# A change to a kernel

A Trainium2 kernel in raw Bass. Each change is traced through the code before it is run; then its result is given, and at the end why.

## The inputs

From the reference program:

~~~python
D_MODEL = 2048
BATCH = 1
SEQ = 256
DEPTH = 2
DEC_BATCH = 8
DEC_SEQ = 8
PAST_LEN = 256
PAGE_SIZE = 128
N_A_LAYERS = DEPTH // 2
N_B_LAYERS = DEPTH - N_A_LAYERS
POOL_WINDOWS = (2, 4, 8, 16)
N_POOL_GROUPS = len(POOL_WINDOWS)
POOL_GROUP_DIM = D_MODEL // N_POOL_GROUPS
POOL_BUF = max(POOL_WINDOWS) - 1
HEAD_DIM = 128
N_HEADS = D_MODEL // HEAD_DIM
N_KV_HEADS = 4
GQA_GROUP = N_HEADS // N_KV_HEADS
N_BRANCH = 3
CMP_BLOCK = 32
CMP_STRIDE = 16
CMP_HIDDEN = HEAD_DIM
SLC_BLOCK = 64
N_SELECT = 16
WINDOW = 512
WIN_QBLOCK = 128
SEL_QBLOCK = 16
N_BUCKETS = 32
MAX_DISTANCE = 128
D_FF = -(-8 * D_MODEL // (3 * 256)) * 256
RMS_EPS = 1e-6
SEL_BIG = 1e3
NEG_INF = -1e30
kernel_name = 'yoco_pool_nsa_decoder_step'
_drawn_inputs = setup_inputs
def setup_inputs(seed: int = 0) -> dict:
    key = jax.random.key(seed)
    ks = jax.random.split(key, 24)
    f32 = jnp.float32
    n_pages = PAST_LEN // PAGE_SIZE
    n_phys = -(-5 * DEC_BATCH * n_pages // 4)
    win_buf = min(WINDOW, PAST_LEN)
    qcols = N_HEADS * HEAD_DIM + N_BRANCH * N_HEADS
    kvcols = N_BRANCH * 2 * N_KV_HEADS * HEAD_DIM
    def nrm(k, shape, scale=1.0):
        return scale * jax.random.normal(k, shape, f32)
    perm = jax.random.permutation(ks[6], n_phys)
    page_table = perm[:DEC_BATCH * n_pages].reshape(DEC_BATCH, n_pages).astype(jnp.int32)
    return {
        'x_prompt': nrm(ks[0], (BATCH, SEQ, D_MODEL)),
        'x_sample': nrm(ks[1], (DEC_BATCH, DEC_SEQ, D_MODEL)),
        'state_pool': nrm(ks[2], (N_A_LAYERS, DEC_BATCH, POOL_BUF, D_MODEL)),
        'cache_cmp_kv': nrm(ks[3], (n_phys, PAGE_SIZE, 2, N_KV_HEADS, HEAD_DIM)),
        'cache_slc_kv': nrm(ks[4], (n_phys, PAGE_SIZE, 2, N_KV_HEADS, HEAD_DIM)),
        'state_win_kv': nrm(ks[5], (DEC_BATCH, win_buf, 2, N_KV_HEADS, HEAD_DIM)),
        'page_table': page_table,
        'norms': 1.0 + nrm(ks[7], (DEPTH, 4, D_MODEL), 0.05),
        'w_pool': nrm(ks[8], (N_A_LAYERS, N_POOL_GROUPS, POOL_GROUP_DIM, POOL_GROUP_DIM), POOL_GROUP_DIM ** -0.5),
        'pool_scale': 1.0 + nrm(ks[9], (N_A_LAYERS, D_MODEL), 0.1),
        'kv_norm': 1.0 + nrm(ks[10], (D_MODEL,), 0.05),
        'w_kv': nrm(ks[11], (D_MODEL, kvcols), D_MODEL ** -0.5),
        'cmp_pos': nrm(ks[12], (2, CMP_BLOCK, HEAD_DIM), 0.1),
        'cmp_w1': nrm(ks[13], (2, CMP_BLOCK, HEAD_DIM, CMP_HIDDEN), (CMP_BLOCK * HEAD_DIM) ** -0.5),
        'cmp_b1': nrm(ks[14], (2, CMP_HIDDEN), 0.01),
        'cmp_w2': nrm(ks[15], (2, CMP_HIDDEN, HEAD_DIM), CMP_HIDDEN ** -0.5),
        'w_q': nrm(ks[16], (N_B_LAYERS, D_MODEL, qcols), D_MODEL ** -0.5),
        'w_o': nrm(ks[17], (N_B_LAYERS, N_HEADS * HEAD_DIM, D_MODEL), (N_HEADS * HEAD_DIM) ** -0.5),
        'rel_bias': nrm(ks[18], (N_BUCKETS, N_HEADS), 0.2),
        'w_ffn_in': nrm(ks[19], (DEPTH, D_MODEL, 2 * D_FF), D_MODEL ** -0.5),
        'w_ffn_out': nrm(ks[20], (DEPTH, D_FF, D_MODEL), D_FF ** -0.5),
    }
def setup_inputs(seed=0):
    import zlib
    import numpy as np
    out = dict(_drawn_inputs(seed))
    spreads = {}
    factors = {'cmp_b1': 8.0}
    for name, (base, spread) in spreads.items():
        noise = np.random.default_rng([zlib.crc32(name.encode()), seed]).standard_normal(out[name].shape)
        drawn = base * np.exp(spread * noise) if base else spread * noise
        out[name] = __import__('jax').numpy.asarray(drawn.astype(out[name].dtype))
    for name, factor in factors.items():
        out[name] = (out[name] * factor).astype(out[name].dtype)
    return out
~~~

## The kernel

This version passes the check below. Parts that the changes do not touch are left out, as marked.

~~~python
from contextlib import ExitStack
import numpy as np
import concourse.bass as bass
from concourse import mybir
F32 = mybir.dt.float32
F32R = mybir.dt.float32r
I32 = mybir.dt.int32
ALU = mybir.AluOpType
ACT = mybir.ActivationFunctionType
AX = mybir.AxisListType
P = 128
D = 2048
KT = D // P
SEQ, DB, DS = 256, 8, 8
NS = DB * DS
NT = SEQ + NS
PAST = 256
# ... lines 18 to 23 left out
BUF = 15
# ... lines 25 to 27 left out
NG = 4
GC = KT // NG
NH, NKV, HD = 16, 4, 128
# ... lines 31 to 33 left out
CB, CS = 32, 16
NCMP = (PAST - CB) // CS + 1
NSUB = PAST // CS
NSEQ = NKV * NSUB
EPS = 1e-6
SCALE = HD ** -0.5
NEG = -1e30
NEW = NS
PW = KT * P
# ... lines 43 to 45 left out
P_KV = P_FFN0 + NQ * PER_Q
N_KVT = NBR * 2 * NKV
P_Q = P_KV + N_KVT
N_QT = NH + 1
P_WO = P_Q + N_QT
P_FFN1 = P_WO + KT
TOFF = KT - NG
C_ID, C_IM, C_HS, C_INV, C_RV = 0, 128, 192, 192 + 3 * 128, 192 + 3 * 128 + NG * NT
# ... lines 54 to 56 left out
NL = PAST + SEQ - P + DS
def plan_sbuf(nc):
    lo = (nc.sbuf_base + 31) // 32 * 32
# ... lines 60 to 64 left out
    used = {}
    def at(name, where, shape, dt=F32, off=None):
        n = int(np.prod(shape[1:])) * 4
        start = used.get(where, 0) if off is None else off
        used[where] = start + (n + 31) // 32 * 32
        return nc.alloc_sbuf_tensor_at(name, list(shape), dt, offset=region[where] + start)
    at.used = used
# ... lines 72 to 82 left out
def build(nc, x, st, gains, consts, onehot, rel, w_pool, w_in0, w_in1, w_out0, w_out1, w_kv, w_q, w_o, flips,
          cmp_data, cmp_w1, cmp_pos, cmp_b1, cmp_w2, slc_k, slc_kv, win_k, win_kv, pages,
          y_out, pool_p_out, pool_s_out, kv_out, win_out):
    at = plan_sbuf(nc)
    h = at("h", "H", [P, KT, NT])
    y = at("y", "Y", [P, KT, NT])
    qT = at("qT", "Y", [P, KT, NT], off=0)
# ... lines 90 to 92 left out
    N_SK = 2 * NKV
    CW = CS + NT
    kv_c = at("kv_c", "HID", [P, N_SK, NT], off=0)
    kv_sk = at("kv_sk", "HID", [P, NKV, CW], off=N_SK * NT * 4)
    kv_r = at("kv_r", "HID", [P, N_KVT - N_SK - NKV, NT], off=(N_SK * NT + NKV * CW) * 4)
    KV_END = (N_KVT * NT + NKV * CS) * 4
    stP = at("stP", "HID", [P, KT, BUF], off=KT * EXT * 4)
    bias_s = at("bias_s", "HID", [P, PAST + DS], off=KV_END)
    bias_n = at("bias_n", "HID", [P, 2 * DB - 1, DS])
    x_hi = at("x_hi", "X", [P, KT, NT], F32R)
    x_lo = at("x_lo", "X", [P, KT, NT], F32R)
# ... lines 104 to 113 left out
    rowsV = at("rowsV", "HID", [P, NP_ALL, CS, 32], off=0)
    stS = at("stS", "X", [P, KT, DB, BUF], off=2 * KT * NT * 4 - KT * DB * BUF * 4)
    w1V = at("w1V", "Z", [P, CB, P], off=0)
    sub1 = at("sub1", "Z", [P, DB * NKV, NSUB])
    brow = at("brow", "Z", [P, P])
# ... lines 119 to 129 stand in the diff
    pastK = at("pastK", "LO", [P, 2, NKV, PAST])
    biasP = at("biasP", "HI", [P, NH, SEQ], off=0)
    SW = 832
    sc = at("sc", "Z", [P, 3, SW], off=0)
    pT = at("pT", "Z", [P, 2, 1024])
    biasSC = at("biasSC", "Z", [P, NC4], off=CB * P * 4 + 2080)
# ... lines 136 to 151 left out
    trow = at("trow", "Z", [NH, NE], off=CB * P * 4)
    pos = at("pos", "S", [P, 2, CB])
    w2 = at("w2", "S", [P, 2, P])
    hcS = at("hcS", "S", [P, 2, DB * NKV * NCMP])
# ... lines 156 to 168 stand in the diff
    tot = at("tot", "S", [P, 3, 6])
    rec = at("rec", "S", [P, 3, 6])
    pgs = at("pgs", "S", [1, NP_ALL], I32)
    rt = at("rt", "S", [P, 8])
    rootT, rT = rt[:, 0:3], rt[:, 3:6]
    ident = cst[:, C_ID:C_ID + P]
    row_dram = nc.dram_tensor("bias_by_distance", (NH, NL), F32, kind="Internal").ap()
    bias_dram = nc.dram_tensor("bias_rows", (NH, P, NL), F32, kind="Internal").ap()
    ps = nc.alloc_psum_tensor("ps", [P, 8, 512], F32)
    STAT = 7
# ... lines 179 to 185 left out
    sem = nc.alloc_semaphore
    x_in, const_in, st_in = [sem("x_in%d" % n) for n in range(4)], sem("const_in"), sem("st_in")
    cmp_half = sem("cmp_half")
    inv_in, w1K_in, sqx_made, x_sum = sem("inv_in"), [sem("w1K_in0"), sem("w1K_in1")], sem("sqx_made"), sem("x_sum")
    gain_in, pos_in = sem("gain_in"), sem("pos_in")
    pages_in, cmpK_in = sem("pages_in"), [sem("cmpK_in0"), sem("cmpK_in1"), sem("cmpK_in2")]
    w1V_in, cmpV_in = sem("w1V_in"), [sem("cmpV_in0"), sem("cmpV_in1")]
# ... lines 193 to 199 stand in the diff
    bank_read = [sem("bank_read0"), sem("bank_read1")]
    hid_hi_made, hid_made, y_zero = sem("hid_hi_made"), sem("hid_made"), sem("y_zero")
    set_made, acc_made = sem("set_made"), sem("acc_made")
    sq_made, stat_made, root_made, r_made = (sem(n) for n in ("sq_made", "stat_made",
                                                                       "root_made", "r_made"))
    rb_made = sem("rb_made")
    yn_made, h_made, hacc_made, hg_made = sem("yn_made"), sem("h_made"), sem("hacc_made"), sem("hg_made")
    y_pool, y_dve = sem("y_pool"), sem("y_dve")
    xhi_made, x_made, x_used = sem("xhi_made"), sem("x_made"), sem("x_used")
    silu_made, sgr_made = sem("silu_made"), sem("sgr_made")
    st_set, ext_made, ext_saved = sem("st_set"), sem("ext_made"), sem("ext_saved")
    mix_made, mixhi_made, mix_ready = sem("mix_made"), sem("mixhi_made"), sem("mix_ready")
    cmp_sum, cmp_pre, cmp_hid, kc_sum, kc_made = (sem(n) for n in ("cmp_sum", "cmp_pre", "cmp_hid", "kc_sum",
                                                                   "kc_made"))
    crow_sum, crow_made, fold_made = sem("crow_sum"), sem("crow_made"), sem("fold_made")
    rowsPV_made, rowsPK_made = sem("rowsPV_made"), sem("rowsPK_made")
    brow_sum, brow_made, b1_sum, b1_made = sem("brow_sum"), sem("brow_made"), sem("b1_sum"), sem("b1_made")
    hgx_made = sem("hgx_made")
    tab_made, trow_sum, trow_made, mask_set, bias_made = (
        sem(n) for n in ("tab_made", "trow_sum", "trow_made", "mask_set", "bias_made"))
    vt_sum, vt_made, vcp_made = sem("vt_sum"), sem("vt_made"), sem("vcp_made")
    vcs_sum, vcs_made = sem("vcs_sum"), sem("vcs_made")
    g_sum, sig_made, gates_made = sem("g_sum"), sem("sig_made"), sem("gates_made")
    s_made, s_read, max_made, exp_made, rec_made, p_made = (sem(n) for n in ("s_made", "s_read", "max_made",
                                                                             "exp_made", "rec_made", "p_made"))
    t_made, pTa_made, pTb_made, o_made, ohi_made, o_read = (sem(n) for n in ("t_made", "pTa_made", "pTb_made",
                                                                             "o_made", "ohi_made", "o_read"))
    oN_sum, oN_made = sem("oN_sum"), sem("oN_made")
    qS_made = sem("qS_made")
    dve_chain, pool_chain = sem("dve_chain"), sem("pool_chain")
# ... lines 230 to 232 left out
    UNITS = NH + DB
# ... lines 234 to 239 left out
    def by_positions(t, g):
        t = t[:, g * GC:(g + 1) * GC, :] if t.shape[1] == KT else t
# ... lines 242 to 247 stand in the diff
    def place(u):
        return 3 * (u - NH) + 1 if u >= NH else 3 * (u // 2) + 2 * (u % 2)
    def c_rows(b):
        return slice(64 * (b % 2), 64 * (b % 2) + NC4)
# ... lines 252 to 254 left out
    KV_PARTS = (0, 3, 6, 8, 10, 12, 16, 20, 24)
# ... lines 256 to 269 left out
    def _(sp):
# ... lines 271 to 309 left out
        half = NP_ALL // 2
# ... lines 311 to 324 left out
        sp.wait_ge(cmp_sum, 1)
# ... lines 326 to 328 left out
        sp.dma_start(w1V[:, :, :], cmp_w1[1]).then_inc(w1V_in, 16)
# ... lines 330 to 339 left out
        for s in range(GC):
            across(P_KV, w_kv, s)
        with sp.Fori(2, N_KVT // 2) as i:
            for j in range(2):
# ... lines 344 to 350 stand in the diff
        sp.wait_ge(trow_out, 16 * (NH // 2))
        sp.dma_start(bias_s[:, :], bass.AP(t, DS - 1, [[P * NL, NH], [NL - 1, DS], [1, PAST + DS]])).then_inc(bias_s_in, 16)
# ... lines 353 to 365 stand in the diff
            for p in range(NPG):
                sp.dma_start(pastK[:, 0, :, p * PAGE:(p + 1) * PAGE], slc_k[page(b * NPG + p)]).then_inc(pastK_in, 16)
            sp.dma_start(pastK[:, 1, :, :], win_k[b]).then_inc(pastK_in, 16)
        def load_values(b):
            if b:
                sp.wait_ge(o_made, place(NH + b - 1) + 1)
# ... lines 372 to 378 stand in the diff
        load_keys(1)
        for b in range(1, DB):
            if b < DB - 1:
                load_keys(b + 1)
            if b == DB // 2:
                sp.wait_ge(s_made, place(PW // NT) + 1)
                sp.dma_start(w_rawY[:, :], w_o[1]).then_inc(raw_in[(P_WO + 1) % 2], 16)
        for i in range(2, KT):
            panel(P_WO + i, 0, w_o[i], PW)
            if i < DB + 2:
                lo, hi = KV_PARTS[i - 2], KV_PARTS[i - 1]
                sp.dma_start(kv_out[:, lo:hi, :], kv_tiles(lo, hi)).then_inc(rows_out, 16)
# ... lines 391 to 401 left out
    def _(act):
        A = nc.scalar.activation
        def hi_split(c, half, width=PW, src=None):
            slot = c % 2
            src = w_raw[:, slot, 0:width] if src is None else src
# ... lines 407 to 412 left out
        def squares(m, src, ready, after=lambda i: None):
# ... lines 414 to 421 left out
        def rms_root(m):
            act.wait_ge(stat_made, m + 1)
            dst, src = (rootT, third_sum(m)[:, :, 0]) if m % 2 else (root[:, :], ps[:, STAT, 0:NT])
# ... lines 425 to 427 left out
        def squares_pre(a, lo, hi):
            for i in range(lo, hi):
                if i >= 4:
                    act.wait_ge(hacc_made, (KT - 2) * a + i - 3)
                dst = sq[:, i % 2, :] if i >= 2 else (acc, r)[i][:, :]
                nc.scalar.square(dst, h[:, i, :]).then_inc(sq_made, 1)
        def gelu(n, c, dst):
            act.wait_ge(cmp_pre, n + 1)
            act.wait_ge(b1_made, c + 1)
            A(dst.rearrange("p (a s) -> p a s", s=NCMP), sub0[:, 0:dst.shape[1] // NCMP, 0:NCMP],
              ACT.Gelu_apprx_tanh, bias=b1e[:, c:c + 1]).then_inc(cmp_hid, 1)
# ... lines 439 to 553 left out
        hi_split(0, 0, src=w_rawX[:, :])
# ... lines 555 to 557 left out
        hi_split(1, 0, src=w_rawX[:, :])
# ... lines 559 to 585 left out
        ffn(P_FFN0, 3, PW, after=lambda: gelu(1, 1, hcS[:, 1, :]))
# ... lines 587 to 597 left out
        for i in range(KT):
            if i < KT - 1:
                act.wait_ge(x_used, i + 1)
            else:
# ... lines 602 to 628 stand in the diff
                act.wait_ge(rec_made, p - 2)
            s3 = p % 3
            for n, (lo, w) in enumerate(SPANS_S if is_sample(p) else SPANS_P):
                last = A(sc[:, s3, lo:lo + w], sc[:, s3, lo:lo + w], ACT.Exp, bias=neg[:, s3, n:n + 1],
                         accum_out=tot[:, s3, n:n + 1])
            last.then_inc(exp_made, 1)
        def copy_p(p):
# ... lines 636 to 638 left out
            nc.scalar.copy(pT[:, p % 2, 0:512], ps[:, 4, :]).then_inc(pTa_made, 1)
        def out_high(p):
            u, bank = unit(p), 6 + p % 2
            if u < NH:
                act.wait_ge(o_made, p + 1)
                nc.scalar.copy(x_hi[:, u, 0:SEQ], ps[:, bank, 0:SEQ]).then_inc(ohi_made, 1)
# ... lines 645 to 659 left out
        def hi_half(n):
            slot, part = P_WO % 2, slice(n * PW // 2, (n + 1) * PW // 2)
            if n == 0:
                act.wait_ge(raw_in[slot], 16 * (P_WO // 2 + 1))
                act.wait_ge(tile_made, tiles_before(P_WO - 1, 0))
# ... lines 665 to 668 left out
        for s in range(UNITS + 4):
# ... lines 670 to 673 left out
            if 2 <= s < UNITS + 2:
                copy_p(s - 2)
            if s < UNITS:
                exps(s)
# ... lines 678 to 683 stand in the diff
                out_rows(s - 3)
            if s == UNITS + 2:
                act.wait_ge(s_read, UNITS)
                hi_split(P_WO + 1, 0, src=w_rawY[:, :])
        sqrt_table()
        squares(5, y, lambda i: act.wait_ge(bank_read[(P_WO + i) % 2], (P_WO + i + TOFF) // 2 + 1),
# ... lines 690 to 694 left out
    def _(dve):
        V = nc.vector
        chain = [0]
        def link(ins):
            chain[0] += 1
            ins.then_inc(dve_chain, 1)
            dve.wait_ge(dve_chain, chain[0])
        def lo_split(c, half, width=PW, src=None):
            slot = c % 2
            src = w_raw[:, slot, 0:width] if src is None else src
            dve.wait_ge(hi_made, half * 2 + (c + 1))
            V.tensor_tensor(w_lo[:, slot, 0:width], src,
                            w_hi[:, slot, 0:width].bitcast(F32), ALU.subtract).then_inc(lo_made, 1)
# ... lines 708 to 721 left out
        def post_norm(a, m, g, c):
# ... lines 723 to 725 left out
            def add(i):
# ... lines 727 to 754 left out
        def last_norm(a, m, g):
# ... lines 756 to 758 left out
            def add(i):
# ... lines 760 to 762 left out
            for i in range(KT):
                j = mine.index(i) % 2 if i in mine else 0
                dst = t_add[j] if i in mine else y[:, i, :]
# ... lines 766 to 783 left out
        def inputs(g):
            c = slice(g * GC, (g + 1) * GC)
            src = hg_back if g == 3 else hg_front[:, c, :]
# ... lines 787 to 801 left out
        def window_sums(g, between=lambda n: None):
            w = 2 ** (g + 1)
            src, bufs = ext[:, g * GC:(g + 1) * GC, :], (winA, winB)
# ... lines 805 to 809 left out
            for n in range(g + 1):
                d, dst = 2 ** n, bufs[n % 2]
                lo = BUF - (w - 2 * d)
# ... lines 813 to 815 left out
                src = dst
# ... lines 817 to 826 left out
        def cmp_join(n, bank, nseq, pages_apart):
            dve.wait_ge(cmp_sum, n + 1)
            if n:
                dve.wait_ge(cmp_hid, n)
            if pages_apart:
                for dst, b_ in ((sub0, bank), (sub1, bank + 1)):
                    for p in range(NPG):
                        d_ = dst[:, :, :].rearrange("p (b h) s -> p b h s", h=NKV)[:, :, :, p * 8:p * 8 + 8]
                        s_ = ps[:, b_, :].rearrange("p (b g h s) -> p b g h s", b=DB, g=NPG, h=NKV)[:, :, p, :, :]
                        last = V.tensor_copy(d_, s_)
            else:
                V.tensor_copy(sub0[:, 0:nseq, :], ps[:, bank, 0:NSEQ].rearrange("p (v s) -> p v s", v=NKV))
                last = V.tensor_copy(sub1p[:, 0:nseq, :], ps[:, bank, P:P + NSEQ].rearrange("p (v s) -> p v s", v=NKV))
            link(last)
            s1 = sub1 if pages_apart else sub1p
            V.tensor_tensor(sub0[:, 0:nseq, 0:NCMP], sub0[:, 0:nseq, 0:NCMP], s1[:, 0:nseq, 1:NSUB],
                            ALU.add).then_inc(cmp_pre, 1)
# ... lines 844 to 859 left out
        lo_split(0, 0, src=w_rawX[:, :])
# ... lines 861 to 863 left out
        lo_split(1, 0, src=w_rawX[:, :])
# ... lines 865 to 887 left out
        def ffn(c, next_width, after=lambda: None):
# ... lines 889 to 948 left out
        def scaled(c, half, dst, bank=None):
            tile_wait(c, half)
            V.tensor_tensor(dst, ps[:, c % 2 if bank is None else bank, 0:NT], r[:, :], ALU.mult).then_inc(bank_read[c % 2], 1)
# ... lines 952 to 958 left out
        V.tensor_copy(trow[:, 0:NL], ps[0:NH, 6, 0:NL]).then_inc(trow_made, 1)
# ... lines 960 to 964 left out
        with dve.Fori(0, N_KVT // 2 - 1 - first_r) as i:
            for j in range(2):
                scaled(P_KV + 2 * first_r + j, i, kv_r[:, i * 2 + j, :])
                lo_split(P_KV + 2 * first_r + 2 + j, i)
        scaled(P_Q - 2, 0, kv_tile(N_KVT - 2))
        lo_split(P_Q, 0)
        for i in range(KT):
# ... lines 972 to 993 stand in the diff
                             rep(cst[:, C_IM:C_IM + NS], 3), ALU.mult))
# ... lines 995 to 1019 stand in the diff
            o = sc[:, s3, :]
            V.scalar_tensor_tensor(out=o[:, 16:272].rearrange("p (r k) -> p r k", r=2),
                                   in0=ps[:, a:a + 2, Q0:Q0 + P], scalar=SCALE,
                                   in1=rep(biasP[:, bias_at(u), P:SEQ], 2), op0=ALU.mult, op1=ALU.add)
            V.scalar_tensor_tensor(out=pick(o, 0, 272, 2, NCMP), in0=pick(ps[:, a, :], Q0 - NCMP, Q1 - Q0, 2, NCMP), scalar=SCALE,
                                   in1=biasC[:, :, bias_at(u), :], op0=ALU.mult, op1=ALU.add)
            link(V.scalar_tensor_tensor(out=o[:, 288:800].rearrange("p (r k) -> p r k", r=2),
                                        in0=ps[:, a:a + 2, Q1:Q1 + SEQ], scalar=SCALE,
                                        in1=rep(biasP[:, bias_at(u), :], 2), op0=ALU.mult, op1=ALU.add))
            V.tensor_reduce(pick(neg[:, s3, :], 0, 3, 2, 1)[:, :, 0], pick(o, 0, 272, 2, NCMP), AX.X, ALU.max,
                            negate=True).then_inc(s_read, 1)
            V.tensor_reduce(neg[:, s3, 1:3], o[:, 16:272].rearrange("p (r k) -> p r k", r=2), AX.X, ALU.max, negate=True)
# ... lines 1032 to 1038 stand in the diff
                dve.wait_ge(t_made, p - 2)
            o = sc[:, s3, :]
            two = ps[:, a:a + 2, :]
# ... lines 1042 to 1049 left out
            V.tensor_reduce(neg[:, s3, 0:1], o[:, 0:NC4], AX.X, ALU.max, negate=True).then_inc(s_read, 1)
            V.tensor_reduce(neg[:, s3, 1:3], ob, AX.X, ALU.max, negate=True).then_inc(max_made, 1)
        def recips(p):
            u, s3 = unit(p), p % 3
            dve.wait_ge(exp_made, p + 1)
            if p >= 3:
                dve.wait_ge(p_made, p - 2)
            n = 6 if u < NH else 3
            link(V.reciprocal(rec[:, s3, 0:n], tot[:, s3, 0:n]))
            if u < NH:
                V.tensor_tensor(rec[:, s3, :].rearrange("p (t r) -> p t r", t=2), rec[:, s3, :].rearrange("p (t r) -> p t r", t=2),
                                gP[:, :, :].rearrange("p t (r h) -> p t r h", h=NH)[:, :, :, u], ALU.mult).then_inc(rec_made, 1)
            else:
                V.tensor_tensor(rec[:, s3, 0:3], rec[:, s3, 0:3], gS[:, :, u - NH], ALU.mult).then_inc(rec_made, 1)
        def copy_p(p):
# ... lines 1065 to 1067 left out
            if is_sample(p):
                V.tensor_copy(pT[:, p % 2, 512:640], ps[:, 5, 0:P])
                rows = c_rows(unit(p) - NH)
                V.tensor_copy(pT[rows, p % 2, 768:896], ps[rows, 5, 256:384]).then_inc(pTb_made, 1)
            else:
                V.tensor_copy(pT[:, p % 2, 512:768], ps[:, 5, 0:256])
                V.tensor_copy(pT[0:NCMP, p % 2, 768:1024], ps[0:NCMP, 5, 256:512]).then_inc(pTb_made, 1)
        def out_low(p):
# ... lines 1076 to 1080 left out
            else:
                o = SEQ + (u - NH) * DS
                V.tensor_tensor(x_lo[:, :, o:o + DS], ps[:, bank, P:2 * P].rearrange("p (h i) -> p h i", h=NH),
                                x_hi[:, :, o:o + DS].bitcast(F32), ALU.subtract).then_inc(o_read, 1)
# ... lines 1085 to 1091 stand in the diff
            if s >= 4:
                out_low(s - 4)
            if s == UNITS:
                dve.wait_ge(s_made, UNITS)
                lo_split(P_WO, 0)
        dve.wait_ge(o_made, UNITS)
        lo_split(P_WO + 1, 0, src=w_rawY[:, :])
        dve.wait_ge(lo_made, P_WO + 2)
        for i in range(KT):
            dve.wait_ge(tile_made, P_WO + TOFF + i + 1)
            V.tensor_copy(y[:, i, :], ps[:, (P_WO + i) % 2, 0:NT]).then_inc(bank_read[(P_WO + i) % 2], 1)
# ... lines 1103 to 1108 left out
    def _(pool):
        G = nc.gpsimd
# ... lines 1111 to 1125 left out
        def ffn(m):
# ... lines 1127 to 1137 left out
            if m == 3:
                pool.wait_ge(cmp_pre, 2)
# ... lines 1140 to 1142 left out
        G.memset(epsc[:, :], EPS).then_inc(hid_made, 1)
        G.memset(ones[:, :], 1.0)
        G.memset(ext[:, :, 0:BUF], 0.0).then_inc(set_made, 1)
# ... lines 1146 to 1154 left out
        pool.dma_start(row_dram[:, :], trow[:, 0:NL]).then_inc(row_out, 16)
        pool.wait_ge(row_out, 16)
# ... lines 1157 to 1170 stand in the diff
        last.then_inc(qS_made, 1)
        for p in range(UNITS):
            s3 = p % 3
            pool.wait_ge(rec_made, p + 1)
            o, f = sc[:, s3, :], rec[:, s3, :]
            if not is_sample(p):
# ... lines 1177 to 1181 left out
                G.tensor_tensor(v, v, spread(f[:, 4:6], SEQ), ALU.mult).then_inc(p_made, 1)
            else:
                W = PAST + NEW
# ... lines 1185 to 1187 left out
                G.tensor_tensor(v, v, spread(f[:, 1:3], W), ALU.mult).then_inc(p_made, 1)
        pool.wait_ge(o_made, UNITS)
# ... lines 1190 to 1197 left out
    def _(pe):
        M = nc.tensor.matmul
        T = nc.tensor.transpose
        def tile(c, half, kt, xh, xl, ready=None, used=None):
            slot = c % 2
            if half is None:
                pe.wait_ge(lo_made, c + 1)
            else:
                pe.wait_ge(lo_made, half * 2 + (c + 1))
                pe.wait_ge(bank_read[slot], half + (c + TOFF) // 2)
            out = ps[:, slot, 0:NT]
            for k in range(kt):
                if ready:
                    ready(k)
                wh, wl = w_hi[:, slot, k * P:(k + 1) * P], w_lo[:, slot, k * P:(k + 1) * P]
                M(out, wh, xh[:, k, :], start=(k == 0), stop=False)
                M(out, wh, xl[:, k, :], start=False, stop=False)
                last = M(out, wl, xh[:, k, :], start=False, stop=(k == kt - 1))
                if used and k < kt - 1:
                    last.then_inc(used, 1)
            last.then_inc(tile_made, 1)
# ... lines 1219 to 1269 left out
        def x_ready(k):
            return lambda i: pe.wait_ge(x_made, 16 * k + i + 1)
# ... lines 1272 to 1365 left out
        pe.wait_ge(cmp_hid, 2)
# ... lines 1367 to 1372 left out
        def bias_row():
            pe.wait_ge(oh_in, 16)
            pe.wait_ge(tab_made, 1)
            M(ps[0:NH, 6, 0:NL], tab[:, :], oh[:, 0:NL], start=True, stop=True).then_inc(trow_sum, 1)
        after_group(P_KV, 4, 8, bias_row)
        with pe.Fori(3, N_KVT // 2 - 1) as i:
            for j in range(2):
# ... lines 1380 to 1404 stand in the diff
            br, t = n // 2, n % 2
            for v in range(NKV):
# ... lines 1407 to 1421 stand in the diff
        for br in range(NBR):
# ... lines 1423 to 1437 stand in the diff
                         start=True, stop=True)
            last.then_inc(kc_sum, 1)
        def new_values():
            pe.wait_ge(vt_made, 2)
            for br in range(2):
                for v in range(NKV):
                    src = kv_tile((br + 1) * 2 * NKV + NKV + v)[:, SEQ:NT]
                    last = M(ps[br * NS:(br + 1) * NS, 5, v * HD:(v + 1) * HD], src, ident, start=True, stop=True)
            last.then_inc(vt_sum, 1)
# ... lines 1447 to 1453 stand in the diff
                v = u // GQ
                q0, q1 = qT[:, u, 0:P], qT[:, u, P:SEQ]
                M(ps[:, a, Q0 - NCMP:Q0 + P], q0, kv_sk[:, v, CS - NCMP:CS + P], start=True, stop=True)
                M(ps[:, a + 1, Q0:Q0 + P], q0, kT(1, v)[:, 0:P], start=True, stop=True)
                M(ps[:, a, Q1 - NCMP:Q1 + SEQ], q1, kv_sk[:, v, CS - NCMP:CS + SEQ], start=True, stop=True)
                M(ps[:, a + 1, Q1:Q1 + SEQ], q1, kT(1, v)[:, 0:SEQ], start=True, stop=True).then_inc(s_made, 1)
                return
            b = u - NH
            if b == 0:
                pe.wait_ge(qS_made, 1)
            pe.wait_ge(pastK_in, 48 * (b + 1))
            def stacked(v):
                return qS[:, b, v * GQ:(v + 1) * GQ, :].rearrange("p h i -> p (h i)"), slice(32 * v, 32 * v + 32)
            M(ps[:, a, PAST + NEW:PAST + NEW + NC4], qS[:, b, :, :].rearrange("p h i -> p (h i)"),
              kcS[:, b * NC4:(b + 1) * NC4], start=True, stop=True)
            for br in range(2):
                for v in range(NKV):
                    q, rows = stacked(v)
                    M(ps[rows, a + br, 0:PAST], q, pastK[:, br, v, :], start=True, stop=True)
            for br in range(2):
                for v in range(NKV):
                    q, rows = stacked(v)
                    last = M(ps[rows, a + br, PAST:PAST + NEW], q, kT(br, v)[:, SEQ:NT], start=True, stop=True)
            last.then_inc(s_made, 1)
        def transposes(p):
# ... lines 1479 to 1491 left out
            W = PAST + NEW
            for br in range(2):
                for t in range(2):
                    n = br * 2 + t
                    lo = 64 + br * (W + NEW) + t * P
# ... lines 1497 to 1532 left out
                M(O, t[:, 512 + 32 * n:544 + 32 * n], vN[:, v], start=False, stop=False)
            M(ps[:, bank, 0:HD], t[c_rows(b), 768:896], vC[c_rows(b), b // 2, :], start=False, stop=True).then_inc(o_made, 1)
# ... lines 1535 to 1547 stand in the diff
            if s >= UNITS and is_sample(s - 4):
                turn_outputs(s - 4)
            if 3 <= s < UNITS + 3:
# ... lines 1551 to 1555 left out
        def heads_ready(k):
            if k == 0:
                pe.wait_ge(o_read, UNITS - 1)
            if k == unit(UNITS - 1):
                pe.wait_ge(o_read, UNITS)
# ... lines 1561 to 1601 left out
def kernel(**inputs):
# ... lines 1603 to 1608 left out
    def panels(w, kt):
        k, n = w.shape
        return w.reshape(kt, P, n // P, P).transpose(2, 1, 0, 3).reshape(n // P, P, kt * P)
# ... lines 1612 to 1620 left out
    w_q = a["w_q"][0]
    w_q = np.concatenate([w_q, np.zeros((D, N_QT * P - w_q.shape[1]), w_q.dtype)], 1)
    cmp_rows = a["cache_cmp_kv"]
    n_pages = cmp_rows.shape[0]
    arrays = {
        "x": chunks(x_all),
        "st": chunks(a["state_pool"][0].reshape(DB * BUF, D)).reshape(P, KT, DB, BUF),
        "gains": gains.reshape(10, KT, P).transpose(2, 0, 1),
        "consts": consts, "onehot": hot, "flips": flip, "rel": a["rel_bias"],
# ... lines 1630 to 1636 stand in the diff
        "cmp_b1": a["cmp_b1"].T, "cmp_w2": a["cmp_w2"].transpose(1, 0, 2),
        "slc_k": a["cache_slc_kv"][:, :, 0].transpose(0, 3, 2, 1),
# ... lines 1639 to 1661 left out
~~~

## The check

Each version is built for the chip and then run in the instruction-level simulator with its race detector on. The run must end, and the outputs must be finite and agree with the reference within bounds. A version can fail by a data race, a semaphore race, a deadlock, NaN or inf, wrong values, a read of memory that it has not written, or a refusal by the build. The simulator fills memory that was never written with NaN and refuses most reads of bytes that still belong to an earlier tile.

## Change 1, to the kernel above

~~~diff
--- before.py
+++ after.py
@@ -119,11 +119,10 @@
     winA = at("winA", "Z", [P, GC, EXT], off=0)
     winB = at("winB", "Z", [P, GC, EXT])
     inv = at("inv", "Z", [P, NG, CS])
-    w1Kp = at("w1Kp", "RAW", [P, CB, P], off=0)
-    w1Vp = at("w1Vp", "Z", [P, CB, P], off=0)
-    crow = at("crow", "X", [P, 2, 2 * P], off=KT * NT * 4)
-    fold = at("fold", "X", [P, NSEQ], off=KT * NT * 4 + 2 * 2 * P * 4)
-    rowsP = at("rowsP", "X", [P, 2, NKV * SEQ], off=KT * NT * 4 + (2 * 2 * P + NSEQ) * 4)
+    w1Kp = at("w1Kp", "Z", [P, CB, P], off=0)
+    w1Vp = at("w1Vp", "RAW", [P, CB, P], off=0)
+    crowV = at("crowV", "X", [P, 2 * P], off=KT * NT * 4)
+    rowsPV = at("rowsPV", "X", [P, NKV * SEQ], off=KT * NT * 4 + 2 * P * 4)
     vP = at("vP", "RAW", [P, 2, 2, NKV * HD], off=0)
     w_rawY = at("w_rawY", "Y", [P, PW], off=0)
     pastV = at("pastV", "LO", [P, 2, 2, NKV * HD], off=0)
@@ -156,13 +155,22 @@
     kcS = at("kcS", "S", [P, DB * NKV * NCMP])
     sub0 = at("sub0", "S", [P, DB * NKV, NSUB])
     hcP = at("hcP", "S", [P, 2, NKV * NCMP])
+    turn_at = at.used["S"]
+    crowK = at("crowK", "S", [P, 2 * P])
+    at.used["S"] = turn_at
     vCP = at("vCP", "S", [P, NKV * HD])
     tab = at("tab", "S", [NBUCK + 1, NH])
     biasC = at("biasC", "S", [P, 2, NH, NCMP])
     gT = at("gT", "S", [P, NT])
     gP = at("gP", "S", [P, 2, 3 * NH])
     vC = hcS[:, :, :].rearrange("p c n -> p (c n)")[:, 0:DB // 2 * HD].rearrange("p (n d) -> p n d", n=DB // 2)
+    turn_at = at.used["S"]
+    fold = at("fold", "S", [P, NSEQ])
+    at.used["S"] = turn_at
     oN = at("oN", "S", [P, P])
+    turn_at = at.used["S"]
+    rowsPK = at("rowsPK", "S", [P, NKV * SEQ])
+    at.used["S"] = turn_at
     qS = at("qS", "S", [P, DB, NH, DS])
     gS = at("gS", "S", [P, 3, DB])
     neg = at("neg", "S", [P, 3, 6])
@@ -193,7 +201,7 @@
     raw_in = [sem("raw_in0"), sem("raw_in1")]
     w1Vp_in, w1Kp_in, oh_in, trow_out = sem("w1Vp_in"), sem("w1Kp_in"), sem("oh_in"), sem("trow_out")
     row_out = sem("row_out")
-    bias_in, bias_s_in = sem("bias_in"), sem("bias_s_in")
+    bias_in, bias_s_in = [sem("bias_in0"), sem("bias_in1")], sem("bias_s_in")
     pastK_in, pastV_in = sem("pastK_in"), sem("pastV_in")
     states_out, rows_out, win_stored, y_stored = sem("states_out"), sem("rows_out"), sem("win_stored"), sem("y_stored")
     hi_made, lo_made, tile_made = sem("hi_made"), sem("lo_made"), sem("tile_made")
@@ -242,6 +250,9 @@
         return t[:, :, BUF:EXT_P], t[:, :, EXT_P:EXT].rearrange("p c (b j) -> p c b j", b=DB)[:, :, :, BUF:EXT_B]
     def bias_at(u):
         return (u + NH // 2) % NH
+    C_BANK = 2, 1
+    def score_bank(p):
+        return 2 * ((p + 1) % 2)
     def unit(p):
         b, k = divmod(p, 3)
         return NH + b if k == 1 else 2 * b + k // 2
@@ -344,7 +355,7 @@
                 panel(P_KV + j, i, w_kv[i * 2 + j], PW)
         section(P_Q, N_QT, w_q, PW)
         sp.wait_ge(trow_sum, 1)
-        sp.dma_start(w1Vp[:, :, :], cmp_w1[1]).then_inc(w1Vp_in, 16)
+        sp.dma_start(w1Kp[:, :, :], cmp_w1[0]).then_inc(w1Kp_in, 16)
         sp.wait_ge(bank_read[(P_Q - 1) % 2], (P_Q - 1 + TOFF) // 2 + 1)
         sp.wait_ge(bank_read[P_Q % 2], (P_Q - 2 + TOFF) // 2 + 1)
         t = bias_dram.tensor
@@ -353,13 +364,9 @@
         def bias_half(n):
             h0 = n * (NH // 2)
             sp.dma_start(biasP[:, bias_at(h0):bias_at(h0) + NH // 2, :],
-                         bass.AP(t, h0 * P * NL + PAST + DS - 1 - P, [[NL - 1, P], [P * NL, NH // 2], [1, SEQ]])).then_inc(bias_in, 16)
+                         bass.AP(t, h0 * P * NL + PAST + DS - 1 - P, [[NL - 1, P], [P * NL, NH // 2], [1, SEQ]])).then_inc(bias_in[n], 16)
         sp.wait_ge(lo_made, P_WO)
-        sp.dma_start(w1Kp[:, :, :], cmp_w1[0]).then_inc(w1Kp_in, 16)
-        sp.wait_ge(tile_made, P_WO - 1 + TOFF)
-        bias_half(0)
-        sp.wait_ge(tile_made, P_WO + TOFF)
-        bias_half(1)
+        sp.dma_start(w1Vp[:, :, :], cmp_w1[1]).then_inc(w1Vp_in, 16)
         def load_keys(b):
             if b:
                 sp.wait_ge(s_made, place(NH + b - 1) + 1)
@@ -372,7 +379,11 @@
             for p in range(NPG):
                 sp.dma_start(pastV[:, 0, p, :], slc_kv[page(b * NPG + p), :, 1, :]).then_inc(pastV_in, 16)
             sp.dma_start(pastV[:, 1, :, :], win_kv[b, :, 1, :].rearrange("(t p) n -> p t n", p=P)).then_inc(pastV_in, 16)
+        sp.wait_ge(tile_made, P_WO - 1 + TOFF)
+        bias_half(0)
         load_keys(0)
+        sp.wait_ge(tile_made, P_WO + TOFF)
+        bias_half(1)
         load_values(0)
         sp.wait_ge(crow_sum, 2)
         panel(P_WO, 0, w_o[0], PW)
@@ -602,27 +613,27 @@
                 act.wait_ge(tile_made, P_Q + TOFF)
             x_high(2, 4, i)
         hi_split(P_Q + 1, 0)
+        act.wait_ge(bank_read[P_Q % 2], (P_Q + TOFF) // 2 + 1)
+        A(gT[:, :], gT[:, :], ACT.Sigmoid).then_inc(sig_made, 1)
+        nc.scalar.copy(rowsPK[:, :].rearrange("p (v t) -> p v t", v=NKV), kv_c[:, 0:NKV, 0:SEQ]).then_inc(rowsPK_made, 1)
         with act.Fori(0, NH // 2 - 1) as i:
             for j in range(2):
                 hi_split(P_Q + 2 + j, i)
         hi_split(P_Q + NH, 0)
-        act.wait_ge(tile_made, P_WO + TOFF)
-        nc.scalar.copy(rowsP[:, 0, :].rearrange("p (v t) -> p v t", v=NKV), kv_c[:, 0:NKV, 0:SEQ]).then_inc(rowsPK_made, 1)
-        act.wait_ge(bank_read[(P_Q + NH) % 2], (P_Q + NH + TOFF) // 2 + 1)
-        A(gT[:, :], gT[:, :], ACT.Sigmoid).then_inc(sig_made, 1)
+        gelu(2, 0, hcP[:, 0, :])
         def copy_vP(n):
             act.wait_ge(vt_sum, n + 1)
             if n == 0:
                 act.wait_ge(crow_sum, 2)
             nc.scalar.copy(vP[:, n // 2, n % 2, :], ps[:, 4 + n, :]).then_inc(vt_made, 1)
-        gelu(2, 1, hcP[:, 1, :])
-        copy_vP(0)
-        copy_vP(1)
-        gelu(3, 0, hcP[:, 0, :])
-        copy_vP(2)
-        copy_vP(3)
-        act.wait_ge(kc_sum, 3)
-        nc.scalar.copy(vCP[0:NCMP, :], ps[0:NCMP, 4, :]).then_inc(vcp_made, 1)
+        def prompt_values():
+            copy_vP(0)
+            copy_vP(1)
+            gelu(3, 1, hcP[:, 1, :])
+            copy_vP(2)
+            copy_vP(3)
+            act.wait_ge(kc_sum, 3)
+            nc.scalar.copy(vCP[0:NCMP, :], ps[0:NCMP, 4, :]).then_inc(vcp_made, 1)
         def exps(p):
             act.wait_ge(max_made, p + 1)
             if p >= 3:
@@ -678,6 +689,7 @@
             if s in (UNITS - 3, UNITS - 2):
                 hi_half(s - (UNITS - 3))
             if s == 0:
+                prompt_values()
                 act.wait_ge(vt_sum, 5)
                 nc.scalar.copy(vN[:, :], ps[:, 5, :]).then_inc(vt_made, 1)
             if s <= UNITS and is_sample(s - 3):
@@ -972,22 +984,13 @@
             x_low(2, 4, i)
         scaled(P_Q - 1, 0, kv_tile(N_KVT - 1))
         lo_split(P_Q + 1, 0)
-        with dve.Fori(0, NH // 2 - 1) as i:
-            for j in range(2):
-                scaled(P_Q + j, i, qT[:, i * 2 + j, :])
-                lo_split(P_Q + 2 + j, i)
-        scaled(P_Q + NH - 2, 0, qT[:, NH - 2, :])
-        lo_split(P_Q + NH, 0)
-        scaled(P_Q + NH - 1, 0, qT[:, NH - 1, :])
-        dve.wait_ge(tile_made, P_WO + TOFF)
-        V.tensor_copy(rowsP[:, 1, :].rearrange("p (v t) -> p v t", v=NKV), kv_c[:, NKV:2 * NKV, 0:SEQ]).then_inc(rowsPV_made, 1)
-        scaled(P_Q + NH, 0, gT[:, :])
-        V.tensor_tensor(fold[:, :], ident[:, 0:NSEQ], ident[:, NSEQ:2 * NSEQ], ALU.add).then_inc(fold_made, 1)
-        def crow_copy(n, c):
-            dve.wait_ge(crow_sum, n + 1)
-            V.tensor_copy(crow[:, c, :], ps[:, 2 + c, 0:2 * P]).then_inc(crow_made, 1)
-        crow_copy(0, 1)
-        cmp_join(2, 3, NKV, False)
+        def crow_copy(c, dst):
+            dve.wait_ge(crow_sum, c + 1)
+            V.tensor_copy(dst[:, :], ps[:, C_BANK[c], 0:2 * P]).then_inc(crow_made, 1)
+        scaled(P_Q, 0, gT[:, :])
+        lo_split(P_Q + 2, 0)
+        scaled(P_Q + 1, 0, qT[:, 0, :])
+        lo_split(P_Q + 3, 0)
         dve.wait_ge(g_sum, 1)
         V.tensor_copy(gP[:, :, :], ps[:, 6, 0:2 * 3 * NH].rearrange("p (t n) -> p t n", t=2))
         link(V.tensor_tensor(gtmp[:, :, :], ps[:, 7, 0:3 * NS].rearrange("p (r n) -> p r n", r=3),
@@ -995,25 +998,43 @@
         V.tensor_scalar(gP[:, 0, 0:NH], gP[:, 0, 0:NH], rv[:, 0:1], None, ALU.mult)
         V.tensor_reduce(gS[:, :, :], gtmp[:, :, :].rearrange("p r (b i) -> p r b i", b=DB), AX.X,
                         ALU.add).then_inc(gates_made, 1)
+        V.tensor_tensor(fold[:, :], ident[:, 0:NSEQ], ident[:, NSEQ:2 * NSEQ], ALU.add).then_inc(fold_made, 1)
         dve.wait_ge(gates_made, 1)
-        dve.wait_ge(mask_set, 1)
-        dve.wait_ge(bias_s_in, 16)
-        V.tensor_copy(bias_n[:, DB - 1, :], bias_s[:, PAST:PAST + DS])
-        for v in range(NKV):
-            rows = slice(32 * v, 32 * v + 32)
-            V.tensor_copy(biasSC[rows, v * NCMP:(v + 1) * NCMP], bias_s[rows, CB - 1:PAST:CS])
-        dve.wait_ge(bias_in, 32)
-        V.tensor_copy(biasC[:, 1, :, :], biasP[:, :, CB - 1:SEQ:CS])
-        n0 = len(range(P + CB - 1, SEQ, CS))
-        V.tensor_copy(biasC[:, 0, :, 0:n0], biasP[:, :, P + CB - 1:SEQ:CS]).then_inc(bias_made, 1)
-        dve.wait_ge(bias_made, 1)
-        crow_copy(1, 0)
-        cmp_join(3, 2, NKV, False)
+        with dve.Fori(0, NH // 2 - 3) as i:
+            for j in range(2):
+                scaled(P_Q + 2 + j, i, qT[:, i * 2 + 1 + j, :])
+                lo_split(P_Q + 4 + j, i)
+        scaled(P_Q + NH - 4, 0, qT[:, NH - 5, :])
+        lo_split(P_Q + NH - 2, 0)
+        scaled(P_Q + NH - 3, 0, qT[:, NH - 4, :])
+        lo_split(P_Q + NH - 1, 0)
+        crow_copy(0, crowK)
+        scaled(P_Q + NH - 2, 0, qT[:, NH - 3, :])
+        lo_split(P_Q + NH, 0)
+        cmp_join(2, C_BANK[0], NKV, False)
         dve.wait_ge(kc_sum, 2)
         V.tensor_copy(kv_sk[:, :, CS - NCMP:CS],
                       ps[:, 3, 0:NKV * NCMP].rearrange("p (v s) -> p v s", v=NKV)).then_inc(kc_made, 1)
+        scaled(P_Q + NH - 1, 0, qT[:, NH - 2, :])
+        dve.wait_ge(mask_set, 1)
+        def compressed_bias(n):
+            rows = slice(bias_at(n * (NH // 2)), bias_at(n * (NH // 2)) + NH // 2)
+            dve.wait_ge(bias_in[n], 16)
+            V.tensor_copy(biasC[:, 1, rows, :], biasP[:, rows, CB - 1:SEQ:CS])
+            n0 = len(range(P + CB - 1, SEQ, CS))
+            V.tensor_copy(biasC[:, 0, rows, 0:n0], biasP[:, rows, P + CB - 1:SEQ:CS]).then_inc(bias_made, 1)
+            dve.wait_ge(bias_made, n + 1)
+        def sample_bias():
+            dve.wait_ge(mask_set, 2)
+            dve.wait_ge(bias_s_in, 16)
+            V.tensor_copy(bias_n[:, DB - 1, :], bias_s[:, PAST:PAST + DS])
+            for v in range(NKV):
+                rows = slice(32 * v, 32 * v + 32)
+                last = V.tensor_copy(biasSC[rows, v * NCMP:(v + 1) * NCMP], bias_s[rows, CB - 1:PAST:CS])
+            link(last)
+        compressed_bias(0)
         def scores_p(p):
-            u, s3, a = unit(p), p % 3, 2 * (p % 2)
+            u, s3, a = unit(p), p % 3, score_bank(p)
             dve.wait_ge(s_made, p + 1)
             if p >= 3:
                 dve.wait_ge(t_made, p - 2)
@@ -1032,7 +1053,7 @@
             V.tensor_reduce(neg[:, s3, 4:6], o[:, 288:800].rearrange("p (r k) -> p r k", r=2), AX.X, ALU.max,
                             negate=True).then_inc(max_made, 1)
         def scores_s(p):
-            b, s3, a = unit(p) - NH, p % 3, 2 * (p % 2)
+            b, s3, a = unit(p) - NH, p % 3, score_bank(p)
             W = PAST + NEW
             dve.wait_ge(s_made, p + 1)
             if p >= 3:
@@ -1085,7 +1106,16 @@
         for s in range(UNITS + 4):
             if s < UNITS:
                 scores_s(s) if is_sample(s) else scores_p(s)
-            if 1 <= s < UNITS + 1:
+            if s == 0:
+                dve.wait_ge(tile_made, P_WO + TOFF)
+                V.tensor_copy(rowsPV[:, :].rearrange("p (v t) -> p v t", v=NKV), kv_c[:, NKV:2 * NKV, 0:SEQ]).then_inc(rowsPV_made, 1)
+                scaled(P_Q + NH, 0, qT[:, NH - 1, :])
+                sample_bias()
+                compressed_bias(1)
+                crow_copy(1, crowV)
+                recips(0)
+                cmp_join(3, C_BANK[1], NKV, False)
+            if 2 <= s < UNITS + 1:
                 recips(s - 1)
             if 2 <= s < UNITS + 2:
                 copy_p(s - 2)
@@ -1157,14 +1187,14 @@
         for n in range(NH // 2):
             pool.wait_ge(tile_made, P_KV + TOFF + 8 + 2 * n)
             pool.dma_start(bias_dram[2 * n:2 * n + 2, :, :], rep(row_dram[2 * n:2 * n + 2, :], P)).then_inc(trow_out, 16)
-        pool.wait_ge(tile_made, P_WO + TOFF)
         G.memset(bias_n[:, :, :], NEG)
-        G.memset(vCP[:, :], 0.0)
-        pool.wait_ge(crow_sum, 1)
         pool.wait_ge(trow_out, 16 * (NH // 2))
         G.memset(biasSC[:, :], NEG)
+        G.memset(biasC[:, :, :, :], NEG).then_inc(mask_set, 1)
+        pool.wait_ge(crow_sum, 1)
         G.memset(pT[:, :, 768:1024], 0.0)
-        G.memset(biasC[:, :, :, :], NEG).then_inc(mask_set, 1)
+        pool.wait_ge(cmp_sum, 3)
+        G.memset(vCP[:, :], 0.0).then_inc(mask_set, 1)
         pool.wait_ge(bank_read[(P_WO - 1) % 2], (P_WO - 1 + TOFF) // 2 + 1)
         for b in range(DB):
             last = G.tensor_copy(qS[:, b, :, :], qT[:, :, SEQ + b * DS:SEQ + (b + 1) * DS])
@@ -1380,25 +1410,18 @@
                 tile(P_KV + j, i, KT, x_hi, x_lo)
         tile(P_Q - 2, 0, KT, x_hi, x_lo)
         tile(P_Q - 1, 0, KT, x_hi, x_lo, used=x_used)
-        tile(P_Q, 0, KT, x_hi, x_lo, x_ready(2))
-        tile(P_Q + 1, 0, KT, x_hi, x_lo)
-        with pe.Fori(1, NH // 2) as i:
-            for j in range(2):
-                tile(P_Q + j, i, KT, x_hi, x_lo)
-        tile(P_Q + NH, 0, KT, x_hi, x_lo)
-        def crow_part(c, w1, lo, hi):
+        def crow_rows(c, w1, rows):
             halves = w1[:, :, :].rearrange("p (a j) f -> p a j f", a=2)
-            for j in range(lo, hi):
+            for j in range(CS):
                 for n in range(2):
                     o, q = n * NKV * SEQ // 2 + j, 64 * (j % 2) + 32 * n
-                    rows = rowsP[:, c, o:o + NKV * SEQ // 2 - CS + 1:CS]
-                    last = M(ps[q:q + 32, 2 + c, 0:2 * P], rows, halves[:, :, j, :], start=(j < 2), stop=(j >= CS - 2))
-            return last
-        def turn_sums(n, c):
+                    last = M(ps[q:q + 32, C_BANK[c], 0:2 * P], rows[:, o:o + NKV * SEQ // 2 - CS + 1:CS], halves[:, :, j, :], start=(j < 2), stop=(j >= CS - 2))
+            last.then_inc(crow_sum, 1)
+        def turn_sums(c, src):
             pe.wait_ge(fold_made, 1)
-            pe.wait_ge(crow_made, n + 1)
+            pe.wait_ge(crow_made, c + 1)
             for half in range(2):
-                last = M(ps[:, 2 + c, half * P:half * P + NSEQ], crow[:, c, half * P:(half + 1) * P], fold[:, :],
+                last = M(ps[:, C_BANK[c], half * P:half * P + NSEQ], src[:, half * P:(half + 1) * P], fold[:, :],
                          start=True, stop=True)
             last.then_inc(cmp_sum, 1)
         def turn_values(n):
@@ -1407,15 +1430,8 @@
                 src = kv_tile((br + 1) * 2 * NKV + NKV + v)[:, t * P:(t + 1) * P]
                 last = T(ps[:, 4 + n, v * HD:(v + 1) * HD], src, ident)
             last.then_inc(vt_sum, 1)
-        turn_values(0)
-        turn_values(1)
-        pe.wait_ge(w1Vp_in, 16)
-        pe.wait_ge(rowsPV_made, 1)
-        crow_part(1, w1Vp, 0, CS).then_inc(crow_sum, 1)
-        pe.wait_ge(w1Kp_in, 16)
-        pe.wait_ge(rowsPK_made, 1)
-        crow_part(0, w1Kp, 0, 6)
-        turn_sums(0, 1)
+        tile(P_Q, 0, KT, x_hi, x_lo, x_ready(2))
+        tile(P_Q + 1, 0, KT, x_hi, x_lo)
         pe.wait_ge(sig_made, 1)
         for t in range(2):
             T(ps[:, 6, t * 3 * NH:(t + 1) * 3 * NH], gT[0:3 * NH, t * P:(t + 1) * P], ident[0:3 * NH, 0:3 * NH])
@@ -1423,15 +1439,21 @@
             last = M(ps[:, 7, br * NS:(br + 1) * NS], cst[0:3 * NH, C_HS + br * P:C_HS + (br + 1) * P],
                      gT[0:3 * NH, SEQ:NT], start=True, stop=True)
         last.then_inc(g_sum, 1)
-        crow_part(0, w1Kp, 6, CS).then_inc(crow_sum, 1)
-        pe.wait_ge(gates_made, 1)
-        turn_values(2)
-        turn_sums(1, 0)
-        turn_values(3)
-        pe.wait_ge(cmp_hid, 4)
-        M(ps[:, 3, 0:NKV * NCMP], w2[:, 0, :], hcP[:, 0, :], start=True, stop=True).then_inc(kc_sum, 1)
-        pe.wait_ge(kc_made, 2)
+        def compressed_keys(k):
+            if k == 12:
+                pe.wait_ge(cmp_hid, 3)
+                M(ps[:, 3, 0:NKV * NCMP], w2[:, 0, :], hcP[:, 0, :], start=True, stop=True).then_inc(kc_sum, 1)
+        with pe.Fori(1, NH // 2 - 1) as i:
+            for j in range(2):
+                tile(P_Q + j, i, KT, x_hi, x_lo)
+        pe.wait_ge(w1Kp_in, 16)
+        pe.wait_ge(rowsPK_made, 1)
+        crow_rows(0, w1Kp, rowsPK)
+        tile(P_Q + NH - 2, 0, KT, x_hi, x_lo)
+        turn_sums(0, crowK)
+        tile(P_Q + NH - 1, 0, KT, x_hi, x_lo, compressed_keys)
         def compressed_values():
+            pe.wait_ge(cmp_hid, 4)
             pe.wait_ge(vt_made, 1)
             for v in range(NKV):
                 last = M(ps[0:NCMP, 4, v * HD:(v + 1) * HD], hcP[:, 1, v * NCMP:(v + 1) * NCMP], w2[:, 1, :],
@@ -1447,7 +1469,7 @@
         def kT(br, v):
             return kv_tile((br + 1) * 2 * NKV + v)
         def scores(p):
-            u, a = unit(p), 2 * (p % 2)
+            u, a = unit(p), score_bank(p)
             if p >= 2:
                 pe.wait_ge(s_read, p - 1)
             if u < NH:
@@ -1535,13 +1557,27 @@
         def turn_outputs(p):
             pe.wait_ge(oN_made, unit(p) - NH + 1)
             T(ps[:, 6 + p % 2, P:2 * P], oN[:, :], ident).then_inc(oN_sum, 1)
-        for s in range(UNITS + 4):
+        pe.wait_ge(kc_made, 2)
+        scores(0)
+        tile(P_Q + NH, 0, KT, x_hi, x_lo)
+        pe.wait_ge(w1Vp_in, 16)
+        pe.wait_ge(bank_read[(P_Q + NH - 1) % 2], (P_Q + NH - 1 + TOFF) // 2 + 1)
+        turn_values(0)
+        turn_values(1)
+        pe.wait_ge(rowsPV_made, 1)
+        crow_rows(1, w1Vp, rowsPV)
+        turn_sums(1, crowV)
+        pe.wait_ge(gates_made, 1)
+        turn_values(2)
+        turn_values(3)
+        pe.wait_ge(cmp_pre, 4)
+        pe.wait_ge(bank_read[(P_Q + NH) % 2], (P_Q + NH + TOFF) // 2 + 1)
+        for s in range(1, UNITS + 4):
             if s < UNITS:
                 scores(s)
-            if s == 0:
-                compressed_values()
             if s == 1:
                 new_values()
+                compressed_values()
             if s == 2:
                 pe.wait_ge(vcp_made, 1)
                 pe.wait_ge(vt_made, 5)
@@ -1630,7 +1666,7 @@
         "w_pool": a["w_pool"][0].reshape(NG, GC, P, GC, P).transpose(0, 2, 3, 1, 4).reshape(NG, P, PW),
         "w_in0": ffn_in(a["w_ffn_in"][0]), "w_in1": ffn_in(a["w_ffn_in"][1]),
         "w_out0": ffn_out(a["w_ffn_out"][0]), "w_out1": ffn_out(a["w_ffn_out"][1]),
-        "w_kv": panels(a["w_kv"], KT), "w_q": panels(w_q, KT), "w_o": panels(a["w_o"][0], KT),
+        "w_kv": panels(a["w_kv"], KT), "w_q": np.roll(panels(w_q, KT), 1, axis=0), "w_o": panels(a["w_o"][0], KT),
         "cmp_data": cmp_rows.reshape(n_pages, PAGE // CS, CS, 2, NKV, HD).transpose(3, 0, 5, 2, 4, 1).reshape(
             2, n_pages, P, CS, NKV * PAGE // CS),
         "cmp_w1": a["cmp_w1"].transpose(0, 2, 1, 3), "cmp_pos": a["cmp_pos"].transpose(2, 0, 1),
~~~

### Trace

1. Hunks in order.
   - `w1Kp` moves to Z and `w1Vp` to RAW. `crow`/`rowsP` split into `crowV`/`rowsPV` (X) and `crowK`/`rowsPK` (S).
   - In S, `crowK` shares bytes with `vCP`, `fold` with `oN`, and `rowsPK` with `qS`.
   - `bias_in` becomes two semaphores. `C_BANK = 2, 1` and `score_bank` are new.
   - SP: `w1Kp` is loaded early and `w1Vp` after `lo_made >= P_WO`. `load_keys(0)` moves between the bias halves.
   - ACT: sigmoid and `rowsPK` move early, `gelu(2)` is key, and `prompt_values` runs at s=0.
   - DVE: the gate tile comes first, q tiles shift by one, and crow, join and bias work interleaves.
   - Pool: memsets are reordered and `mask_set` reaches 2.
   - PE: K compression sits among the q tiles, and `scores(0)` precedes the last tile. Host: `w_q` is rolled by one panel.

2. Tile mapping. The roll puts the gates at `P_Q` and head k at `P_Q+1+k`. DVE: `P_Q`→`gT`, `P_Q+1`→`qT[0]`. `Fori(0, 5)` has first trip tiles 2,3→heads 1,2, middle trip 6,7→5,6, last trip 10,11→9,10. Then 12→11 (`NH-5`), 13→12, 14→13, 15→14, and at s=0 16→15. The `lo_split` sequence is 2, 3, 4..13, 14, 15, 16. PE `Fori(1, 7)` gives tiles 2..13, then 14, 15, 16. No panel is missed.

3. Sizes in S. `crowK` is 1024 B against `vCP` at 2048 B. `fold` is 256 B against `oN` at 512 B. `rowsPK` is 4*256*4 = 4096 B and `qS` is 8*16*8*4 = 4096 B. Nothing spills into a neighbour.

4. Is each alias dead in time?
   - `vCP` memset waits `cmp_sum, 3`, which follows `turn_sums(0, crowK)`.
   - `qS` is written after `bank_read` for tile `P_WO-1`, later in PE order than `crow_rows(0)`.
   - `oN` is first written for p=1 after its `o_made`, beyond `turn_sums(1)`.
   - `rowsPV` and `crowV` lie in `x_lo`. The DVE copy waits `tile_made, P_WO + TOFF`, so no tile still reads there. `out_low(0)` comes after `o_made`.

5. Does `w1Kp_in` close a cycle? SP issues it after `section(P_Q, ...)`, whose last panel should need slot 0 freed by `lo_split(P_Q+14)` (the panel body is left out). That split follows `scaled(P_Q+12)`, and PE runs tile 12 before `pe.wait_ge(w1Kp_in, 16)`. `rowsPK_made` is incremented before ACT's loop. It progresses.

6. K chain.
   - `crow_rows(0)` raises `crow_sum` to 1 and `crow_copy(0, crowK)` follows. PE does tile 14, whose split is made before that copy, then `turn_sums(0)` raises `cmp_sum` to 3.
   - DVE does `scaled(14)`, `lo_split(16)`, then join 2 on bank 2, giving `cmp_pre` 3. ACT has done `hi_split(16)` after tile 14, then `gelu(2, 0, ...)`, giving `cmp_hid` 3.
   - PE inside tile 15 at k=12 waits for 3 and issues the bank 3 matmul, away from the open group in bank 1. Then `kc_sum` 2, `kc_made` 2, `scores(0)`. No wait points backward.

7. Parity. `C_BANK[1]` and the halves of HI/LO rely on `P_Q` even; `P_FFN0` is left out. The earlier form loaded `biasP` slots 8..15, bytes 8192 onward of HI, once tile `P_Q+15` was done while tile 16 could still read the other slot. That needs `P_Q+15` odd. Then `pastK`, at LO byte 8192, is slot 1 of `w_lo`, free after tile 15, so the moved `load_keys(0)` is covered.

8. PSUM at the hand-over. `scores(0)` takes banks 2 and 3. Join 2 and the copy from bank 3 precede `kc_made`. Tile 16 takes bank 0. `crow_rows(1)` takes bank 1 after the `bank_read` wait for tile `P_Q+NH-1`. `scores(1)` takes banks 0 and 1 after `cmp_pre, 4` (join 3 has read bank 1) and `bank_read` for tile 16. A middle case, p=12, uses 2,3 behind `s_read, 11`, i.e. the read of p=10.

9. Last scores: p=23 now gives banks 0 and 1, while output tile `P_WO` (odd) writes bank 1. Can it overwrite unread scores? Its operands need `lo_split(P_WO)`, issued at s=24 after DVE's `scores_p(23)`. The tile waits `lo_made`, and VectorE is strict FIFO, so those reads are finished.

10. Z and RAW. `sc` slot 0 overlaps `w1Kp`, but its first write follows `s_made` 1, after `crow_rows(0)`. `pT[:, :, 768:1024]` starts at byte 13056 and is memset after `crow_sum, 1`; its slot 1 part overlaps `trow`, already stored by the `row_out` wait. `w1Vp` fills both raw slots only after `lo_made >= P_WO`. `copy_vP(0)` waits `crow_sum, 2` before writing `vP`.

11. The s=0 knot.
    - ACT runs `exps(0)` before `prompt_values`, so DVE's `recips(0)` receives `exp_made`.
    - PE needs `rowsPV_made`, which DVE supplies after tile 16. `sample_bias` needs `mask_set` 2, due after `cmp_sum` 3 and `trow_out`. `compressed_bias(1)` needs `bias_in[1]`, issued after tile 16.
    - `crow_copy(1)`, `turn_sums(1)` and join 3 (with `cmp_hid` 3) follow. `gelu(3, 1)` needs `cmp_pre` 4 and `b1_made` 2, and copies 0 and 1 only `vt_sum`. `recips(1)` starts at s=2, so unit 0 is not repeated.

12. PE at s=1: `new_values` waits `vt_made, 2`, then `compressed_values` waits `cmp_hid, 4`. ACT copies 0 and 1, does the gelu, copies 2 and 3, takes `kc_sum` 3, then `vt_sum` 5. Both sides advance. At s=2 `vt_made, 5` and `vcp_made` protect banks 4 to 7.

13. Masks. `biasC` is memset before `mask_set` 1, and DVE then fills rows 8..15 for heads 0..7. Rows 0..7 are filled at s=0, long before head 8 at p=12. The `bias_n` memset lost its wait on all tiles; its HID bytes lie past `KV_END`, and the preceding `tile_made` wait for KV tiles is after the FFN. The `vCP` zeroes precede the ACT copy through `mask_set` 2, DVE and `cmp_pre` 4.

14. Gates. Sigmoid waits for `scaled(P_Q)`, and banks 6 and 7 are written after `sig_made`, beyond the `trow` read. `turn_values(2)` waits `gates_made`. The placement of `gtmp` and `sub1p` is left out; both are now written at other times, and that stays open.

15. Weighing: every printed alias, bank and wait closes. The riskiest new access is `crow_rows(1)` and then `scores(1)` in bank 1, closed by the tile 15 `bank_read` wait and `pe.wait_ge(cmp_pre, 4)`. The residual risk is the unseen homes of `gtmp` and `sub1p`. The version is expected to pass.

Verdict before the run: it passes the check (chance of passing: 79 in 100).

### Result

The version passed the check.

## Why change 1 passed

A near version failed with a semaphore race:

~~~text
SemaphoreRace: SP (I-820) increments semaphore 128:bias_in from 16 to 32 and is not ordered after DVE (I-4203)'s wait for it >= 16, which can be met by SP (I-789) (incremented it to 16) and also by this update: on hardware the wait may pass after either.
~~~

From that version to this one:

~~~diff
--- before.py
+++ after.py
@@ -202,5 +202,5 @@
     w1Vp_in, w1Kp_in, oh_in, trow_out = sem("w1Vp_in"), sem("w1Kp_in"), sem("oh_in"), sem("trow_out")
     row_out = sem("row_out")
-    bias_in, bias_s_in = sem("bias_in"), sem("bias_s_in")
+    bias_in, bias_s_in = [sem("bias_in0"), sem("bias_in1")], sem("bias_s_in")
     pastK_in, pastV_in = sem("pastK_in"), sem("pastV_in")
     states_out, rows_out, win_stored, y_stored = sem("states_out"), sem("rows_out"), sem("win_stored"), sem("y_stored")
@@ -365,5 +365,5 @@
             h0 = n * (NH // 2)
             sp.dma_start(biasP[:, bias_at(h0):bias_at(h0) + NH // 2, :],
-                         bass.AP(t, h0 * P * NL + PAST + DS - 1 - P, [[NL - 1, P], [P * NL, NH // 2], [1, SEQ]])).then_inc(bias_in, 16)
+                         bass.AP(t, h0 * P * NL + PAST + DS - 1 - P, [[NL - 1, P], [P * NL, NH // 2], [1, SEQ]])).then_inc(bias_in[n], 16)
         sp.wait_ge(lo_made, P_WO)
         sp.dma_start(w1Vp[:, :, :], cmp_w1[1]).then_inc(w1Vp_in, 16)
@@ -1020,5 +1020,5 @@
         def compressed_bias(n):
             rows = slice(bias_at(n * (NH // 2)), bias_at(n * (NH // 2)) + NH // 2)
-            dve.wait_ge(bias_in, 16 * (n + 1))
+            dve.wait_ge(bias_in[n], 16)
             V.tensor_copy(biasC[:, 1, rows, :], biasP[:, rows, CB - 1:SEQ:CS])
             n0 = len(range(P + CB - 1, SEQ, CS))
~~~

The change splits one bias wait into two. The kernel before it waited once, `dve.wait_ge(bias_in, 32)`, a total that needs both half loads. Now `compressed_bias(0)` runs before the unit loop and `compressed_bias(1)` at s == 0.

SP issues `bias_half(1)` after `sp.wait_ge(tile_made, P_WO + TOFF)`. PE reaches that count through `scores(0)` and the tile of `P_Q + NH`, and neither waits for DVE to have passed its first bias wait. Nothing orders the second load's increment after the first load's increment either, so it can arrive while DVE still waits for the first.

With one `bias_in`, the near version's `dve.wait_ge(bias_in, 16 * (n + 1))` was ambiguous at 16. The message says so: DVE (I-4203) waits for >= 16, and SP (I-789) or SP (I-820) can meet it. These are likely the two `bias_half` calls.

`.then_inc(bias_in[n], 16)` with `dve.wait_ge(bias_in[n], 16)` gives each wait one producer.

The ordering rule comes from the message. The Trainium skill's DMA page adds why it matters: engines finish independently, so two DMAs in flight on one semaphore can fill the count before the first has landed. Stale `biasP` in `biasC` on a chip is not run.

The trace in hindsight. The forecast was right. The bank and alias steps, 4 and 6 to 13, carried it. One clause of step 11 is false: it says that copies 0 and 1 need only `vt_sum`, but `copy_vP(0)` also waits `crow_sum, 2`, as step 10 states. The slip is harmless, because PE raises `crow_sum` to 2 in `crow_rows(1)` without needing that copy.

The trace did miss the main risk. Step 1 notes that `bias_in` becomes two semaphores and step 11 that the second half is issued after tile 16, yet no step asks whether one semaphore would have let that load meet the first wait. Step 15 named bank 1 as the riskiest access instead.

Step 5 leaned on the left-out body of `panel`, step 7 on the left-out `P_FFN0`, and step 14 left `gtmp` and `sub1p` open. The pass shows that the simulator found no fault in them on the schedule it ran; it settles nothing about the chip.

To carry over. When one wait for the total of two DMAs is split into a wait per DMA, check whether the later DMA's increment is ordered after the earlier wait or after the earlier DMA's increment; if it is ordered after neither, each needs its own semaphore.
